# A change to a kernel

A Trainium2 kernel in Tile. Each change is traced through the code before it is run; then its result is given, and at the end why.

## The inputs

From the reference program:

~~~python
D_MODEL = 1024
BATCH = 1
SEQ = 512
DEPTH = 1
GRID_W = 64
CTX_LEN = 256
N_MIXERS = 4
EPS = 1e-6
N_MOD = 6
FNET_GROUPS = 4
FNET_GROUP_DIM = D_MODEL // FNET_GROUPS
NA_HEADS = 16
NA_HEAD_DIM = D_MODEL // NA_HEADS
NA_WIN_ROWS = 8
NA_WIN_COLS = 16
SG_CHUNK = 128
SG_GROUPS = 4
SG_DIM = D_MODEL
SG_GROUP_DIM = SG_DIM // SG_GROUPS
ATT_HEADS = 16
ATT_KV_HEADS = 4
ATT_GROUP = ATT_HEADS // ATT_KV_HEADS
ATT_HEAD_DIM = D_MODEL // ATT_HEADS
ATT_Q_BLOCK = 128
ROPE_THETA = 10000.0
FFN_DIM = 2816
FFN_CONV = 3
MIX_WIDTH = D_MODEL
RWKV_WIDTH = MIX_WIDTH // 2
POOL_WIDTH = MIX_WIDTH - RWKV_WIDTH
HEAD_SIZE = 64
N_HEADS = RWKV_WIDTH // HEAD_SIZE
D_DECAY_LORA = max(32, int(round(1.8 * RWKV_WIDTH ** 0.5 / 32)) * 32)
D_AAA_LORA = max(32, int(round(1.8 * RWKV_WIDTH ** 0.5 / 32)) * 32)
D_GATE_LORA = max(32, int(round(0.6 * RWKV_WIDTH ** 0.8 / 32)) * 32)
POOL_WINDOWS = (2, 4, 8, 16)
N_POOL_GROUPS = len(POOL_WINDOWS)
RWKV_COLS = sum(SPLIT_SIZES[:6])
def setup_inputs(seed=0):
    out = dict(first_inputs(seed))
    for name, value in second_inputs(seed + 1).items():
        if name != "x":
            out[name + "_2"] = value
    return out
def setup_inputs(seed=0):
    import zlib
    import numpy as np
    out = dict(_drawn_inputs(seed))
    spreads = {}
    factors = {'b_mod': 4.217,
     'g_norm_mix': 8.0,
     'g_norm_ffn': 7.515,
     'b_ffn_conv': 38.191,
     'w_lora_up_2': 7.835,
     'a0_2': 4.908,
     'ln_b_2': 8.0,
     'k_k_2': 3.08}
    for name, (base, spread) in spreads.items():
        noise = np.random.default_rng([zlib.crc32(name.encode()), seed]).standard_normal(out[name].shape)
        drawn = base * np.exp(spread * noise) if base else spread * noise
        out[name] = jnp.asarray(drawn.astype(out[name].dtype))
    for name, factor in factors.items():
        out[name] = (out[name] * factor).astype(out[name].dtype)
    return out
~~~

## The kernel

This version passes the check below. Parts that the changes do not touch are left out, as marked.

~~~python
import math
import numpy as np
import concourse.bass as bass
import concourse.tile as tile
from concourse import mybir
F32 = mybir.dt.float32
F32R = mybir.dt.float32r
F16 = mybir.dt.float16
AF = mybir.ActivationFunctionType
ALU = mybir.AluOpType
MULT, ADD, SUB = ALU.mult, ALU.add, ALU.subtract
P = 128
S = 512
D = 1024
KD = D // P
FF = 2816
NF = FF // P
THIRDS = ((0, 8), (8, 15), (15, 22))
NPAIR = 4
NCH = S // P
C0 = math.exp(-0.5)
FSCALE = 1.0 / math.sqrt(512.0 * 256.0)
_VEC = [
# ... lines 24 to 29 left out
_OFF = {}
# ... lines 31 to 34 left out
NV = _n
def _cols(v):
    return np.ascontiguousarray(np.reshape(v, (-1, P)).T)
def _blocks(w):
    k, m = w.shape
    return np.ascontiguousarray(w.reshape(k // P, P, m // P, P).transpose(2, 1, 0, 3)).reshape(m // P, P, k)
# ... lines 41 to 68 left out
_VP = np.concatenate([np.r_[j * P + 64:j * P + P, j * P:j * P + 64] for j in range(NPAIR)])
def _layout(inp):
# ... lines 71 to 81 left out
    def glu(g, u):
        return np.ascontiguousarray(np.stack([_blocks(g), _blocks(u)], axis=1))
# ... lines 84 to 96 left out
    parts = [w[:, 1536:1600], z64, w[:, 1600:1696], z32]
# ... lines 98 to 109 left out
    def put(name, v):
        o, n = _OFF[name]
        vec[:, o:o + n] = _cols(v)
# ... lines 113 to 121 left out
    put("nm", a["mix_norm_2"][0])
    put("n2", a["ffn2_norm_2"][0])
    put("nf", a["final_norm_2"])
    mu = a["mu_shift_2"][0]
# ... lines 126 to 136 left out
    put("gneps", np.full(P, 64e-5, f))
    sg = np.ones(P, f)
    sg[0] = -1.0
    put("sgn", sg)
    out["vec"] = vec
    out["lmat"], out["c32"], out["c16"] = _consts()
    return out
def _build(nc, tc, A, outT, tap=None):
    PSUM = bass.MemoryType.PSUM
    V, SC, G, PE = nc.vector, nc.scalar, nc.gpsimd, nc.tensor
    if tap is None:
        def tap(name, ap):
            pass
    def tt(out, a, b, op, eng=V):
        eng.tensor_tensor(out=out, in0=a, in1=b, op=op)
    def stt(out, a, s, b, op0, op1, eng=V):
        eng.scalar_tensor_tensor(out=out, in0=a, scalar=s, in1=b, op0=op0, op1=op1)
    def act(out, a, func, scale=1.0, bias=0.0):
        SC.activation(out=out, in_=a, func=func, scale=scale, bias=bias)
    pp_cm = tc.tile_pool(name="pp", bufs=1)
    pp = pp_cm.__enter__()
    wp_cm = tc.tile_pool(name="wp", bufs=2)
    wp = wp0 = wp_cm.__enter__()
    vec = pp.tile([P, NV], F32, name="vec")
    nc.sync.dma_start(out=vec, in_=A["vec"])
    def vc(name, j=0, n=1):
        o, w = _OFF[name]
        return vec[:, o + j:o + j + n]
    h = [pp.tile([P, S], F32, name=f"h{k}") for k in range(KD)]
    xh = [pp.tile([P, S], F32R, name=f"xh{k}") for k in range(KD)]
    xl = [pp.tile([P, S], F32R, name=f"xl{k}") for k in range(KD)]
    ones = pp.tile([P, P], F32, name="ones")
    V.memset(ones, 1.0)
    wsel = {"q": None, "n": 0}
    def wload(ap, n):
        wsel["n"] += 1
        wp = wp0 if wsel["q"] is None or wsel["n"] % 2 else wsel["q"]
        raw = wp.tile([P, 1024], F32, tag="raw", name="raw")
        nc.sync.dma_start(out=raw[:, :n], in_=ap)
        wh = wp.tile([P, 1024], F32R, tag="wh", name="wh")
        SC.copy(wh[:, :n], raw[:, :n])
        wl = wp.tile([P, 1024], F32R, tag="wl", name="wl")
        tt(wl[:, :n], raw[:, :n], wh[:, :n].bitcast(F32), SUB)
        return wh, wl
    def gemm(ps, w, ks, rh, rl, first, last, k0=0):
        wh, wl = w
        n = len(ks)
        for i, k in enumerate(ks):
            cs = slice((k0 + i) * P, (k0 + i + 1) * P)
            f, l = first and i == 0, last and i == n - 1
            PE.matmul(ps, wh[:, cs], rh[k], start=f, stop=False)
            PE.matmul(ps, wh[:, cs], rl[k], start=False, stop=False)
            PE.matmul(ps, wl[:, cs], rh[k], start=False, stop=l)
    def split(k, src, scale):
        act(xh[k], src, AF.Copy, scale=scale)
        stt(xl[k], src, scale, xh[k].bitcast(F32), MULT, SUB)
    class Stat:
        def __init__(self, pool, name, tags=("st_acc", "st_sq"), bufs=2):
            self.pool, self.name, self.n, self.tags, self.bufs = pool, name, 0, tags, bufs
            self.acc = pool.tile([P, S], F32, tag=tags[0], name=name + "_acc", **({} if bufs is None else {"bufs": bufs}))
            self.last = None
        def add(self, src, scale=1.0):
            if self.n == 0:
                act(self.acc, src, AF.Square, scale=scale)
            else:
                sq = self.pool.tile([P, S], F32, tag=self.tags[1], name="sq", **({} if self.bufs is None else {"bufs": self.bufs}))
                act(sq, src, AF.Square, scale=scale)
                if self.n == KD - 1:
                    self.last = sq
                else:
                    tt(self.acc, self.acc, sq, ADD, eng=G)
            self.n += 1
        def sums(self, psp, tag, bufs=None):
            ps = psp.tile([P, S], F32, tag=tag, name=self.name + "_ps", **({} if bufs is None else {"bufs": bufs}))
            PE.matmul(ps, ones, self.acc, start=True, stop=False)
            PE.matmul(ps, ones, self.last, start=False, stop=True)
            return ps
    def rstd(ps, out, tmp, scale=1.0 / D):
        act(tmp, ps, AF.Sqrt, scale=scale, bias=vc("eps"))
        V.reciprocal(out=out, in_=tmp)
    mods = {}
    cact = pp.tile([P, 8], F32, name="cact")
    def mod_steps(ci, pool, psp, ptag, pbufs, rawp):
        acc = pool.tile([P, D], F32, tag="macc", name=f"macc{ci}", bufs=2 if ci < 5 else 1)
        for k in range(KD):
            raw = rawp()
            nc.sync.dma_start(out=raw, in_=A["w_mod"][ci, k])
            if k == 0:
                act(acc, raw, AF.Copy, scale=cact[:, 0:1])
            else:
                stt(acc, raw, cact[:, k:k + 1], acc, MULT, ADD)
            yield
        m = pp.tile([P, 8], F32, name=f"mod{ci}")
        for hh in range(2):
            pm = psp.tile([P, 4, P], F32, tag=ptag, name="pm", **({} if pbufs is None else {"bufs": pbufs}))
            for j in range(4):
                cs = slice((hh * 4 + j) * P, (hh * 4 + j + 1) * P)
                PE.matmul(pm[:, j, 0:96], acc[:, cs], ones[:, 0:96], start=True, stop=True)
            tt(m[:, hh * 4:hh * 4 + 4], pm[:, :, 0], vc("b_mod", ci * 8 + hh * 4, 4), ADD)
        mods[ci] = m
        yield
    with tc.tile_pool(name="wqs", bufs=2) as wq, tc.tile_pool(name="sp", bufs=1) as sp, tc.tile_pool(name="ps0", bufs=4, space=PSUM) as psp:
        wsel["q"] = wq
        xab = sp.tile([P, 4, D], F32, name="xab")
        for i in (0, 2, 1, 3):
            nc.sync.dma_start(out=xab[:, i, :], in_=A["xab"][i])
        lm = sp.tile([P, 2, 1024], F32, name="lm")
        for i in range(2):
            nc.sync.dma_start(out=lm[:, i, :], in_=A["lmat"][i])
        act(cact, vc("c", 0, 8), AF.Silu)
        def mod_in(ci):
            return mod_steps(ci, sp, psp, "aux", 2, lambda: sp.tile([P, D], F32, tag="mraw", name="mraw", bufs=3))
        ssq = sp.tile([P, 4], F32, name="ssq")
        rs = sp.tile([P, 4], F32, name="rs")
        for i in range(4):
            junk = sp.tile([P, D], F32, tag="tb", name="junk", bufs=2)
            SC.activation(out=junk, in_=xab[:, i, :], func=AF.Square, accum_out=ssq[:, i:i + 1])
        act(rs, ssq, AF.Sqrt, scale=1.0 / D, bias=vc("eps"))
        V.reciprocal(out=rs, in_=rs)
        rsg = sp.tile([P, 1], F32, name="rsg")
        tt(rsg, rs[:, 2:3], vc("sgn"), MULT)
        xe = [sp.tile([P, D], F32, name=f"xe{i}") for i in range(2)]
        xo = [sp.tile([P, D], F32, name=f"xo{i}") for i in range(2)]
        xeo = sp.tile([P, D], F32, name="xeo")
        for i in range(2):
            tb = sp.tile([P, D], F32, tag="tb", name="tb", bufs=2)
            act(tb, xab[:, 2 + i, :], AF.Copy, scale=rs[:, 2 + i:3 + i])
            stt(xe[i], xab[:, i, :], rs[:, i:i + 1], tb, MULT, ADD)
            stt(xo[i], xab[:, i, :], rs[:, i:i + 1], tb, MULT, SUB)
            if i == 0:
                tb = sp.tile([P, D], F32, tag="tb", name="tb", bufs=2)
                act(tb, xab[:, 2, :], AF.Copy, scale=rsg)
                stt(xeo, xab[:, 0, :], rs[:, 0:1], tb, MULT, ADD)
        gs1 = sp.tile([P, 8], F32, name="gs1")
        sh1 = sp.tile([P, 8], F32, name="sh1")
        def mod_half(ci, gname, gs, sh):
            yield from mod_in(ci)
            m, hf = mods[ci], ci - 3 if ci > 2 else ci
            cs = slice(4 * hf, 4 * hf + 4)
            stt(gs[:, cs], m[:, 0:4], 1.0, vc(gname, 4 * hf, 4), ADD, MULT)
            V.tensor_copy(sh[:, cs], m[:, 4:8])
        for _ in mod_half(0, "g_mix", gs1, sh1):
            pass
        for g in range(4):
# ... lines 281 to 283 left out
            Z = []
            for t in range(2):
                ct = 2 * g + t
                cs = slice(ct * P, (ct + 1) * P)
                ps = psp.tile([P, S], F32, tag="mm", name="zps", bufs=6)
# ... lines 289 to 293 left out
                z = sp.tile([P, S], F32, tag="Z", name="Z", bufs=4)
# ... lines 295 to 297 left out
            for t in range(2):
                ct = 2 * g + t
                ps = psp.tile([P, S], F32, tag="mm", name="gps", bufs=6)
# ... lines 301 to 306 left out
                gsn = sp.tile([P, 255], F32, tag="gsn", name="gsn", bufs=2)
                SC.copy(gsn, ps[:, 257:512])
                F = sp.tile([P, S], F32, tag="F", name="F", bufs=2)
# ... lines 310 to 319 left out
        gs2 = pp.tile([P, 8], F32, name="gs2")
        sh2 = pp.tile([P, 8], F32, name="sh2")
        def later():
            yield from mod_in(2)
            yield from mod_half(3, "g_ffn", gs2, sh2)
            yield from mod_half(4, "g_ffn", gs2, sh2)
        lat = later()
        for _ in range(5):
            next(lat)
        st = Stat(sp, "s1")
        for m in range(KD):
            w = wload(A["fnet"][m], 1024)
            ps = psp.tile([P, S], F32, tag="mm", name="fps", bufs=6)
            gemm(ps, w, range(KD), xh, xl, True, True)
            for _ in range(4):
                next(lat, None)
# ... lines 336 to 339 left out
        tmp = sp.tile([P, S], F32, name="r1t")
        R = sp.tile([P, S], F32, name="r1")
        rstd(st.sums(psp, "aux", 2), R, tmp)
        for k in range(KD):
            zz = sp.tile([P, S], F32, tag="F", name="zz", bufs=2)
            tt(zz, h[k], R, MULT)
            z2 = sp.tile([P, S], F32, tag="Z", name="z2", bufs=4)
            act(z2, zz, AF.Identity, scale=gs2[:, k:k + 1], bias=sh2[:, k:k + 1])
            SC.copy(xh[k], z2)
            tt(xl[k], z2, xh[k].bitcast(F32), SUB)
            tap(f"z{k}", z2)
    def ffn(psp, fp, gu, dn, hidden, down_scale, post):
        ring = {}
        def emit_up(fs):
            ws, pss = {}, {}
            for f in fs:
                for i in range(2):
                    ws[f, i] = wload(A[gu][f, i], 1024)
                    pss[f, i] = psp.tile([P, S], F32, tag="mm", name=f"up{i}")
            if len(fs) == 1:
                steps = [range(KD)]
            else:
                steps = [range(KD - 1), [KD - 1]]
            for s in steps:
                for f in fs:
                    for i in range(2):
                        gemm(pss[f, i], ws[f, i], s, xh, xl, s[0] == 0, s[-1] == KD - 1, k0=s[0])
            for f in fs:
                hm = hidden(f, pss[f, 0], pss[f, 1])
                hh = fp.tile([P, S], F32R, tag="hmh", name="hmh", bufs=11)
                SC.copy(hh, hm)
                hl = fp.tile([P, S], F32R, tag="hml", name="hml", bufs=11)
                tt(hl, hm, hh.bitcast(F32), SUB)
                ring[f] = (hh, hl)
        nxt = 0
        for ti, (a, b) in enumerate(THIRDS):
            want = list(range(nxt, min(b + 1, NF)))
            if nxt == 0:
                emit_up(want[:2])
                want = want[2:]
            for f in want:
                emit_up([f])
            nxt = min(b + 1, NF)
            lastt = ti == len(THIRDS) - 1
            rh = {f: ring[f][0] for f in range(a, b)}
            rl = {f: ring[f][1] for f in range(a, b)}
            for m in range(KD):
                w = wload(A[dn][m, :, a * P:b * P], (b - a) * P)
                ps = psp.tile([P, S], F32, tag="mm", name="dps")
                gemm(ps, w, range(a, b), rh, rl, True, True)
                stt(h[m], ps, down_scale(m), h[m], MULT, ADD)
                if lastt:
                    post(m)
    R1 = pp.tile([P, S], F32, name="R1")
    with tc.tile_pool(name="wq0", bufs=2) as wq, tc.tile_pool(name="f0", bufs=1) as fp, tc.tile_pool(name="ps1", bufs=8, space=PSUM) as psp:
        wsel["q"] = wq
        def hidden0(f, pg, pu):
            t = fp.tile([P, S], F32, tag="cv", name="cv", bufs=2)
            act(t, pg, AF.Identity, scale=vc("cw1", f), bias=vc("cb", f))
            stt(t[:, 1:S], pg[:, 0:S - 1], vc("cw0", f), t[:, 1:S], MULT, ADD)
            stt(t[:, 0:S - 1], pg[:, 1:S], vc("cw2", f), t[:, 0:S - 1], MULT, ADD)
            s = fp.tile([P, S], F32, tag="sl", name="sl", bufs=2)
            act(s, t, AF.Silu)
            hm = fp.tile([P, S], F32, tag="hm", name="hm", bufs=2)
            tt(hm, s, pu, MULT)
            for _ in range(2):
                next(mod5, None)
            return hm
        mod5 = mod_steps(5, fp, psp, "mm", None, lambda: wq.tile([P, D], F32, tag="raw", name="mraw"))
        gfn = fp.tile([P, 8], F32, name="gfn")
        tt(gfn, vc("g_final", 0, 8), vc("n1", 0, 8), MULT)
        sa, sb = Stat(fp, "s2a"), Stat(fp, "s2b")
        def post0(m):
            split(m, h[m], gfn[:, m:m + 1])
            sa.add(h[m])
            sb.add(h[m], scale=vc("g_final", m))
        ffn(psp, fp, "gu0", "dn0", hidden0, lambda m: mods[5][:, m:m + 1], post0)
        tmp = fp.tile([P, S], F32, name="r2t")
        Ra = fp.tile([P, S], F32, name="r2a")
        rstd(sa.sums(psp, "mm"), Ra, tmp)
        Ra2 = fp.tile([P, S], F32, name="r2a2")
        tt(Ra2, Ra, Ra, MULT)
        tmp2 = fp.tile([P, S], F32, name="r2t2")
        tt(tmp2, sb.sums(psp, "mm"), Ra2, MULT)
        tmp3 = fp.tile([P, S], F32, name="r2t3")
        Rb = fp.tile([P, S], F32, name="r2b")
# ... lines 426 to 430 left out
    def glu_hidden(fp, R):
        def hidden(f, pg, pu):
            t = fp.tile([P, S], F32, tag="cv", name="cv", bufs=2)
            tt(t, pg, R, MULT)
            s = fp.tile([P, S], F32, tag="sl", name="sl", bufs=2)
            act(s, t, AF.Silu)
            u = fp.tile([P, S], F32, tag="uu", name="uu", bufs=2)
            tt(u, pu, R, MULT)
            hm = fp.tile([P, S], F32, tag="hm", name="hm", bufs=2)
            tt(hm, s, u, MULT, eng=G)
            return hm
        return hidden
    R2 = pp.tile([P, S], F32, name="R2")
    with tc.tile_pool(name="wq1", bufs=2) as wq, tc.tile_pool(name="f1", bufs=1) as fp, tc.tile_pool(name="ps2", bufs=8, space=PSUM) as psp:
        wsel["q"] = wq
        s3 = Stat(fp, "s3")
        def post1(m):
            split(m, h[m], vc("nm", m))
            s3.add(h[m])
        ffn(psp, fp, "gu1", "dn1", glu_hidden(fp, R1), lambda m: 0.5, post1)
        tmp = fp.tile([P, S], F32, name="r3t")
        rstd(s3.sums(psp, "mm"), R2, tmp)
        for k in range(KD):
            tap(f"x3_{k}", h[k])
    wsel["q"] = None
    dr_cm = tc.tile_pool(name="dr", bufs=1, space=bass.MemoryType.DRAM)
    dr = dr_cm.__enter__()
    hres = [dr.tile([P, S], F32, name=f"hres{k}") for k in range(KD)]
    for k in range(KD):
        nc.gpsimd.dma_start(out=hres[k], in_=h[k])
    with tc.tile_pool(name="rk", bufs=1) as rk, tc.tile_pool(name="ps3", bufs=1, space=PSUM) as psp:
        c32 = rk.tile([P, 704], F32, name="c32")
        nc.gpsimd.dma_start(out=c32, in_=A["c32"])
        c16 = rk.tile([P, 1024], F16, name="c16")
        nc.gpsimd.dma_start(out=c16, in_=A["c16"])
        sm = rk.tile([P, 1536], F32, name="sm")
# ... lines 467 to 471 left out
        om = rk.tile([P, 14], F32, name="om")
        o = _OFF["mu_g0"][0]
        V.tensor_scalar(out=om, in0=vec[:, o:o + 14], scalar1=-1.0, scalar2=1.0, op0=MULT, op1=ADD)
        omka = rk.tile([P, 4], F32, name="omka")
        V.tensor_scalar(out=omka, in0=vc("k_a", 0, 4), scalar1=-1.0, scalar2=1.0, op0=MULT, op1=ADD)
        Sb = [None] + [rk.tile([P, P], F32, name=f"S{i}") for i in (1, 2, 3)]
        for t in Sb[1:]:
            G.memset(t, 0.0)
        phis = [rk.tile([P, 2, P], F32, name=f"phi{i}") for i in range(2)]
        for t in phis:
            G.memset(t, 0.0)
        def T(tag, n=S, dt=F32, bufs=1):
            return rk.tile([P, n], dt, tag=tag, name=tag, bufs=bufs)
        def T4(tag, dt=F32, bufs=1):
            return rk.tile([P, NCH, P], dt, tag=tag, name=tag, bufs=bufs)
        def bank(tag):
            return psp.tile([P, S], F32, tag=tag, name=tag, bufs={"pj": 2, "mm": 4, "qq": 2}[tag])
        def ch(t):
            return t.rearrange("p (c n) -> p c n", c=NCH)
        def bc(m):
            return m.unsqueeze(1).to_broadcast([P, NCH, P])
        def mm4(ps, lhs, rhs):
            for c in range(NCH):
                PE.matmul(ps[:, c * P:(c + 1) * P], lhs(c), rhs(c), start=True, stop=True)
        def proj(mt):
            w = wload(A["win"][mt], 1024)
            ps = bank("pj")
            for k in range(KD):
                gemm(ps, w, [k], xh, xl, k == 0, k == KD - 1, k0=k)
                if k % 2:
                    yield
            return ps
        def shifted(mt, mi, tag, bufs=1):
            ps = yield from proj(mt)
            pr = T("praw", 520)
            G.memset(pr[:, 0:1], 0.0)
            tt(pr[:, 1:513], ps, R2, MULT)
            t = T("psh")
            act(t, pr[:, 0:512], AF.Copy, scale=vec[:, o + mi:o + mi + 1])
            out = T(tag, bufs=bufs)
            stt(out, pr[:, 1:513], om[:, mi:mi + 1], t, MULT, ADD)
            yield
            return out
        def lora(base, rhs, j, tag):
            ps = bank(tag)
            PE.matmul(ps, sm[:, base + j * P:base + (j + 1) * P], rhs, start=True, stop=True)
            return ps
        L = {}
        prep, mid = {}, {}
        ys = [None] * 8
        def p_stage(j):
            if j == 0:
# ... lines 524 to 527 left out
                act(L["sgm"], L["sgm"], AF.Sigmoid)
            ps = lora(0, L["th"], j, "qq")
            sg = T("sg")
            act(sg, ps, AF.Sigmoid, bias=vc("w0", j))
            ps = lora(512, L["g0"], j, "qq")
            a = T("a")
            act(a, ps, AF.Sigmoid, bias=vc("a0", j))
            yield
            cum = T("cum")
            for c in range(NCH):
                cs = slice(c * P, (c + 1) * P)
                V.tensor_tensor_scan(out=cum[:, cs], data0=ones, data1=sg[:, cs], initial=0.0, op0=MULT, op1=ADD)
            dl = rk.tile([P, NCH, 129], F32, tag="dl", name="dl")
            cumc = ch(cum)
            tt(dl[:, :, 1:129], cumc, cumc[:, :, 63:64].to_broadcast([P, NCH, P]), SUB)
            V.tensor_scalar(out=dl[:, :, 0:1], in0=cumc[:, :, 63:64], scalar1=-1.0, scalar2=None, op0=MULT)
            gm = rk.tile([P, 4], F32, tag="gm", name="gm", bufs=2)
            tt(gm[:, 0:3], dl[:, 0:3, 128], cumc[:, 1:4, 63], ADD)
            act(gm[:, 0:3], gm[:, 0:3], AF.Exp, scale=-C0)
            em = rk.tile([P, NCH, P], F32, tag="sg", name="em")
            act(em, dl[:, :, 1:129], AF.Exp, scale=C0)
            ep = dl
            act(ep, dl, AF.Exp, scale=-C0)
            yield
            k = yield from shifted(2 + 3 * j, 6 + j, "k")
            kk = T("kk")
            act(kk, k, AF.Copy, scale=vc("k_k", j))
            kq = T("cum")
            act(kq, k, AF.Square, scale=vc("k_k", j))
            ps = bank("qq")
            PE.matmul(ps, blk, kq, start=True, stop=True)
            V.tensor_scalar(out=kq, in0=ps, scalar1=1e-24, scalar2=None, op0=ALU.max)
            act(kq, kq, AF.Sqrt)
            V.reciprocal(out=kq, in_=kq)
            tt(kk, kk, kq, MULT)
            be = T("be")
            tt(be, kk, a, MULT, eng=G)
            tt(ch(be), ch(be), em, MULT, eng=G)
            kf = T("kf", bufs=2)
            act(kf, a, AF.Identity, scale=vc("k_a", j), bias=omka[:, j:j + 1])
            tt(kf, kf, k, MULT)
            ka = T("ka")
            tt(ch(ka), ch(kf), em, MULT, eng=G)
            al = kk
            tt(ch(al), ch(kk), ep[:, :, 0:128], MULT)
            yield
            r = yield from shifted(3 + 3 * j, 2 + j, "a")
# ... lines 575 to 581 left out
        def m_stage(j):
            d = prep[j]
            al, be, ka, rho, v, gm = d["al"], d["be"], d["ka"], d["rho"], d["v"], d["gm"]
            AR = rk.tile([P, NCH, 2, 2, P], F32, tag="AR", name="AR")
# ... lines 586 to 590 left out
            AQ = rk.tile([P, NCH, 2, 2, P], F32, tag="AQ", name="AQ")
            BQ = rk.tile([P, NCH, 2, 2, P], F32, tag="BQ", name="BQ")
# ... lines 593 to 614 left out
            vt, bt, kt = T("vt"), T("bt"), T("kt")
            def tokm(src, dst):
                ps = bank("mm")
                for c in range(NCH):
                    PE.transpose(ps[:, c * P:(c + 1) * P], src[:, c * P:(c + 1) * P], ident)
                if dst is not None:
                    SC.copy(dst, ps)
                else:
                    for hh in range(2):
                        q = slice(64 * hh, 64 * hh + 64)
                        SC.copy(rh[hh][:, :, q], ch(ps)[:, :, q])
            def gmat(hh):
                ps = bank("mm")
                mm4(ps, lambda c: BQ[:, c, hh, 0, :], lambda c: vt[:, c * P:(c + 1) * P])
                q = slice(64 - 64 * hh, 128 - 64 * hh)
                SC.mul(rh[hh][:, :, q], ch(ps)[:, :, q], -1.0)
# ... lines 631 to 633 left out
            for lev in range(1, 7):
# ... lines 635 to 648 left out
                for hh in range(2):
                    e = lambda t: t.rearrange("p c (n two b) -> p c n two b", two=2, b=b)
                    if lev < 6:
# ... lines 652 to 655 left out
                        ps2 = bank("mm")
                        for c in range(NCH):
                            PE.matmul(ps2[:, c * 64:(c + 1) * 64], xn[hh][:, c, :], e(TT[hh])[:, c, :, 1, :],
                                      start=True, stop=True)
                        pv = lambda t: t[:, 0:256].rearrange("p (c n b) -> p c n b", c=NCH, b=b)
                        tt(e(Tm[hh])[:, :, :, 0, :], e(Tm[hh])[:, :, :, 0, :], pv(ps), ADD)
                        tt(e(TT[hh])[:, :, :, 1, :], e(TT[hh])[:, :, :, 1, :], pv(ps2), ADD)
                    else:
                        ps2 = bank("mm")
                        mm4(ps2, lambda c: xn[hh][:, c, :], lambda c: TT[hh][:, c, :])
                        TT32[hh] = T4(f"TT32{hh}")
# ... lines 667 to 670 left out
            X = [None, None]
            for hh in range(2):
                ps = bank("mm")
                mm4(ps, lambda c: TT32[hh][:, c, :], lambda c: rh[hh][:, c, :])
                X[hh] = T4(f"X{hh}")
                SC.copy(X[hh], ch(ps))
                yield
            for it in range(1):
                rr = [None, None]
                for hh in range(2):
                    ps = bank("mm")
                    mm4(ps, lambda c: AQ[:, c, hh, 0, :], lambda c: X[hh][:, c, :])
                    rr[hh] = T4(f"rr{hh}")
                    tt(rr[hh], rh[hh], ch(ps), SUB)
                    yield
                for hh in range(2):
                    ps = bank("mm")
                    mm4(ps, lambda c: TT32[hh][:, c, :], lambda c: rr[hh][:, c, :])
                    tt(X[hh], X[hh], ch(ps), ADD)
                    yield
            y0 = T("y0", bufs=2)
            rt = rk.tile([P, 3, P], F32, tag="rt", name="rt", bufs=2)
            for hh in range(2):
                q, z = slice(64 * hh, 64 * hh + 64), slice(64 - 64 * hh, 128 - 64 * hh)
                ps = bank("mm")
                for c in range(NCH):
                    cs = slice(c * P, (c + 1) * P)
                    PE.matmul(ps[:, cs], X[hh][:, c, :], AQ[:, c, hh, 1, :], start=True, stop=False,
                              skip_group_check=True)
                    PE.matmul(ps[z, cs], vt[:, c * P + 64 - 64 * hh:c * P + 128 - 64 * hh], BQ[:, c, hh, 1, :],
                              start=False, stop=True, skip_group_check=True)
                tt(rt[q], ch(rho)[q, 1:4], ch(ps)[q, 1:4], SUB)
                SC.copy(y0[z], ps[z])
                yield
            phi = phis[j % 2]
            ps = bank("mm")
            psq = bank("mm")
            for c in (1, 2):
                for hh in range(2):
                    q = slice(64 * hh, 64 * hh + 64)
                    PE.matmul(ps[q, (c - 1) * 64:c * 64], X[hh][:, c, q], bt[:, c * P + 64 * hh:c * P + 64 * hh + 64],
                              start=True, stop=True)
            for c in range(3):
                for hh in range(2):
# ... lines 715 to 717 left out
                    PE.matmul(psq[q, c * 64:(c + 1) * 64], kt[:, kc], vt[:, c * P + 64 - 64 * hh:c * P + 128 - 64 * hh],
                              start=True, stop=False)
                    PE.matmul(psq[q, c * 64:(c + 1) * 64], bt[:, kc], X[hh][:, c, z], start=False, stop=True)
            for hh in range(2):
                q = slice(64 * hh, 64 * hh + 64)
                tt(phi[q, :, q], ident[q, q].unsqueeze(1).to_broadcast([64, 2, 64]),
                   ps[q, 0:128].rearrange("p (c n) -> p c n", c=2), SUB)
            psi = rk.tile([P, 3, 64], F32, tag="psi", name="psi", bufs=2)
            for c in range(3):
                act(psi[:, c, :], psq[:, c * 64:(c + 1) * 64], AF.Copy, scale=gm[:, c:c + 1])
            yield
            mid[j] = dict(y0=y0, rt=rt, phi=phi, psi=psi)
        def q_stage(j):
            d, e = prep[j], mid[j]
            rt, phi, psi, gm = e["rt"], e["phi"], e["psi"], d["gm"]
            yps = bank("qq")
            for c in range(3):
                ps = None
                if c > 0:
                    ps = bank("qq")
                    PE.matmul(ps[:, 0:P], phi[:, c - 1, :], Sb[c], start=True, stop=True)
                for hh in range(2):
                    q, z = slice(64 * hh, 64 * hh + 64), slice(64 - 64 * hh, 128 - 64 * hh)
                    if c == 0:
                        V.tensor_copy(Sb[1][q, z], psi[q, 0, :])
                    else:
                        stt(Sb[c + 1][q, z], ps[q, z], gm[q, c:c + 1], psi[q, c, :], MULT, ADD)
                PE.matmul(yps[:, c * P:(c + 1) * P], Sb[c + 1], rt[:, c, :], start=True, stop=True)
                yield
            y = e["y0"]
            tt(y[:, P:S], y[:, P:S], yps[:, 0:384], ADD)
            tap(f"yr{j}", y)
            ps = bank("qq")
            PE.matmul(ps, blk, y, start=True, stop=True)
            stt(y, ps, -1.0 / 64.0, y, MULT, ADD)
            yield
            yq = T("yq")
            act(yq, y, AF.Square)
            ps = bank("qq")
            PE.matmul(ps, blk, yq, start=True, stop=True)
            act(yq, ps, AF.Sqrt, scale=1.0 / 64.0, bias=vc("gneps"))
            V.reciprocal(out=yq, in_=yq)
            yield
            tt(y, y, yq, MULT)
            act(y, y, AF.Identity, scale=vc("ln_w", j), bias=vc("ln_b", j))
            brk = rk.tile([P, P], F32, tag="brk", name="brk")
            act(brk, blkx, AF.Copy, scale=vc("r_k", j))
            ps = bank("qq")
            PE.matmul(ps, brk, d["rkf"], start=True, stop=True)
            bv = T("yq")
            tt(bv, ps, d["v"], MULT)
            tt(y, y, bv, ADD, eng=G)
            yield
            ps = lora(1024, L["sgm"], j, "qq")
            yf = h[4 + j] if j < 3 else T("kk")
            tt(yf, y, ps, MULT)
            tap(f"yf{j}", yf)
            ys[j] = yf
            yield
        def pool_stage():
            wpl = wp.tile([P, 1024], F32, tag="raw", name="wpl")
            nc.sync.dma_start(out=wpl[:, 0:512], in_=A["wpool"])
            wpk = T("be")
            SC.copy(wpk, wpl[:, 0:512])
            for gi, win in enumerate((2, 4, 8, 16)):
                ps = yield from proj(14 + gi)
                cur = T("pw", 528, bufs=2)
                G.memset(cur[:, 0:16], 0.0)
                tt(cur[:, 16:528], ps, R2, MULT)
                pl = T("psh")
                G.tensor_scalar(out=pl, in0=cur[:, 16:528], scalar1=-1.0, scalar2=0.0, op0=MULT, op1=ADD)
                w = 1
                while w < win:
                    nx = T("pw", 528, bufs=2)
                    G.memset(nx[:, 0:16], 0.0)
                    tt(nx[:, 16:528], cur[:, 16:528], cur[:, 16 - w:528 - w], ADD, eng=G)
                    cur = nx
                    w *= 2
                stt(pl[:, 16:512], cur[:, 32:528], 1.0 / win, pl[:, 16:512], MULT, ADD)
                tt(cur[:, 16:32], cur[:, 16:32], cnt[:, gi * 16:gi * 16 + 16], MULT)
                tt(pl[:, 0:16], cur[:, 16:32], pl[:, 0:16], ADD)
                yield
                ps = bank("qq")
                PE.matmul(ps, wpk[:, gi * P:(gi + 1) * P], pl, start=True, stop=True)
                yf = h[gi]
                act(yf, ps, AF.Copy, scale=vc("pool_scale", gi))
                tap(f"yf{4 + gi}", yf)
                ys[4 + gi] = yf
                yield
            for k in (4, 5, 6, 7):
                ysplit(k)
                yield
        def ysplit(k):
            src = ys[k]
            SC.copy(xh[k], src)
            tt(xl[k], src, xh[k].bitcast(F32), SUB)
            m = k - 4 if k >= 4 else k + 4
            nc.gpsimd.dma_start(out=h[m], in_=hres[m])
        s4 = Stat(rk, "s4", ("sg", "cum"), None)
        def wout_stage():
            for m in range(KD - 1):
                w = wload(A["wout"][m], 1024)
                ps = bank("pj")
                for i, k in enumerate((4, 5, 6, 7, 0, 1, 2)):
                    gemm(ps, w, [k], xh, xl, i == 0, i == 6, k0=k)
                    if i % 2:
                        yield
                tt(h[m], h[m], ps, ADD)
                yield
        def wout_tail():
            w7 = wload(A["wout"][7], 1024)
            ps7 = bank("mm")
            gemm(ps7, w7, [4, 5, 6, 7], xh, xl, True, False, k0=4)
            gemm(ps7, w7, [0, 1, 2], xh, xl, False, False, k0=0)
            w = [wp.tile([P, 1024], F32R, tag=t, name="w3" + t) for t in ("wh", "wl")]
            raw = wp.tile([P, 1024], F32, tag="raw", name="raw3")
            nc.sync.dma_start(out=raw.rearrange("p (m n) -> p m n", m=8),
                              in_=A["wout"][:, :, 384:512].rearrange("m p n -> p m n"))
            SC.copy(w[0], raw)
            tt(w[1], raw, w[0].bitcast(F32), SUB)
            ysplit(3)
            for m in range(KD):
                if m < KD - 1:
                    ps = bank("mm")
                    gemm(ps, w, [3], xh, xl, True, True, k0=m)
                else:
                    ps = ps7
                    gemm(ps, w, [3], xh, xl, False, True, k0=m)
                tt(h[m], h[m], ps, ADD)
                s4.add(h[m])
            for m in (0, 1, 2, 4, 5, 6, 3, 7):
                split(m, h[m], vc("n2", m))
                tap(f"x4_{m}", h[m])
        def drive(main, *fill):
            fill = [[g, r, 0.0] for g, r in fill]
            for _ in main:
                for f in fill:
                    f[2] += f[1]
                    while f[2] >= 1.0 and f[0] is not None:
                        f[2] -= 1.0
                        if next(f[0], "end") == "end":
                            f[0] = None
            for f in fill:
                if f[0] is not None:
                    for _ in f[0]:
                        pass
        drive(p_stage(0))
        for j in range(NPAIR):
            fills = [(p_stage(j + 1) if j < 3 else pool_stage(), 0.6)]
            if j > 0:
                fills.insert(0, (q_stage(j - 1), 0.4))
            drive(m_stage(j), *fills)
        for k in (0, 1, 2):
            ysplit(k)
        drive(wout_stage(), (q_stage(3), 0.5))
        wout_tail()
        tmp = T("psh")
        rstd(s4.sums(psp, "mm", 4), R1, tmp)
    dr_cm.__exit__(None, None, None)
    with tc.tile_pool(name="wq2", bufs=2) as wq, tc.tile_pool(name="f2", bufs=1) as fp, tc.tile_pool(name="ps4", bufs=8, space=PSUM) as psp:
        wsel["q"] = wq
        s5 = Stat(fp, "s5")
        def post2(m):
            s5.add(h[m])
        ffn(psp, fp, "gu2", "dn2", glu_hidden(fp, R1), lambda m: 0.5, post2)
        tmp = fp.tile([P, S], F32, name="r5t")
        R5 = fp.tile([P, S], F32, name="r5")
        rstd(s5.sums(psp, "mm"), R5, tmp)
        for k in range(KD):
            ot = fp.tile([P, S], F32, tag="ot", name="ot", bufs=8)
            stt(ot, h[k], vc("nf", k), R5, MULT, MULT)
            eng = nc.sync if k % 2 == 0 else nc.scalar
            eng.dma_start(out=outT[k], in_=ot)
    wp_cm.__exit__(None, None, None)
    pp_cm.__exit__(None, None, None)
def kernel(**inputs):
    import concourse.bacc as bacc
    from concourse.bass_utils import run_bass_kernel_spmd
    arrays = _layout(inputs)
    nc = bacc.Bacc("TRN2", target_bir_lowering=False, num_devices=1)
    A = {k: nc.dram_tensor("in_" + k, v.shape, mybir.dt.from_np(v.dtype), kind="ExternalInput").ap()
         for k, v in arrays.items()}
    outT = nc.dram_tensor("out_0", (KD, P, S), F32, kind="ExternalOutput").ap()
    with tile.TileContext(nc) as tc:
        _build(nc, tc, A, outT)
    r = run_bass_kernel_spmd(nc, [{"in_" + k: v for k, v in arrays.items()}], core_ids=[0])
    got = r.results[0]["out_0"]
    return np.ascontiguousarray(np.reshape(got, (D, S)).T)[None]
~~~

## The check

Each version is built for the chip and then run in the instruction-level simulator with its race detector on. The run must end, and the outputs must be finite and agree with the reference within bounds. A version can fail by a data race, a semaphore race, a deadlock, NaN or inf, wrong values, a read of memory that it has not written, or a refusal by the build. The simulator fills memory that was never written with NaN and refuses most reads of bytes that still belong to an earlier tile. Tile gives a tile its slot at its first write; tiles of one tag take their slots in the order in which the code first writes them, while other ready work may be reordered; a deadlock over slots is found when the kernel is built.

## Change 1, to the kernel above

~~~diff
--- before.py
+++ after.py
@@ -155,7 +155,7 @@
         SC.activation(out=out, in_=a, func=func, scale=scale, bias=bias)
     pp_cm = tc.tile_pool(name="pp", bufs=1)
     pp = pp_cm.__enter__()
-    wp_cm = tc.tile_pool(name="wp", bufs=2)
+    wp_cm = tc.tile_pool(name="wp", bufs=3)
     wp = wp0 = wp_cm.__enter__()
     vec = pp.tile([P, NV], F32, name="vec")
     nc.sync.dma_start(out=vec, in_=A["vec"])
@@ -235,8 +235,7 @@
             tt(m[:, hh * 4:hh * 4 + 4], pm[:, :, 0], vc("b_mod", ci * 8 + hh * 4, 4), ADD)
         mods[ci] = m
         yield
-    with tc.tile_pool(name="wqs", bufs=2) as wq, tc.tile_pool(name="sp", bufs=1) as sp, tc.tile_pool(name="ps0", bufs=4, space=PSUM) as psp:
-        wsel["q"] = wq
+    with tc.tile_pool(name="sp", bufs=1) as sp, tc.tile_pool(name="ps0", bufs=4, space=PSUM) as psp:
         xab = sp.tile([P, 4, D], F32, name="xab")
         for i in (0, 2, 1, 3):
             nc.sync.dma_start(out=xab[:, i, :], in_=A["xab"][i])
@@ -356,10 +355,7 @@
                 for i in range(2):
                     ws[f, i] = wload(A[gu][f, i], 1024)
                     pss[f, i] = psp.tile([P, S], F32, tag="mm", name=f"up{i}")
-            if len(fs) == 1:
-                steps = [range(KD)]
-            else:
-                steps = [range(KD - 1), [KD - 1]]
+            steps = [[k] for k in range(KD)] if fs[0] == 0 else [range(KD)]
             for s in steps:
                 for f in fs:
                     for i in range(2):
@@ -375,8 +371,8 @@
         for ti, (a, b) in enumerate(THIRDS):
             want = list(range(nxt, min(b + 1, NF)))
             if nxt == 0:
-                emit_up(want[:2])
-                want = want[2:]
+                emit_up(want[:1])
+                want = want[1:]
             for f in want:
                 emit_up([f])
             nxt = min(b + 1, NF)
@@ -477,7 +473,7 @@
         Sb = [None] + [rk.tile([P, P], F32, name=f"S{i}") for i in (1, 2, 3)]
         for t in Sb[1:]:
             G.memset(t, 0.0)
-        phis = [rk.tile([P, 2, P], F32, name=f"phi{i}") for i in range(2)]
+        phis = [rk.tile([P, 2, P], F32, name="phi")]
         for t in phis:
             G.memset(t, 0.0)
         def T(tag, n=S, dt=F32, bufs=1):
@@ -503,7 +499,7 @@
             return ps
         def shifted(mt, mi, tag, bufs=1):
             ps = yield from proj(mt)
-            pr = T("praw", 520)
+            pr = T("praw", 528)
             G.memset(pr[:, 0:1], 0.0)
             tt(pr[:, 1:513], ps, R2, MULT)
             t = T("psh")
@@ -537,7 +533,7 @@
             for c in range(NCH):
                 cs = slice(c * P, (c + 1) * P)
                 V.tensor_tensor_scan(out=cum[:, cs], data0=ones, data1=sg[:, cs], initial=0.0, op0=MULT, op1=ADD)
-            dl = rk.tile([P, NCH, 129], F32, tag="dl", name="dl")
+            dl = T("dl", 528)[:, 0:516].rearrange("p (c n) -> p c n", c=NCH)
             cumc = ch(cum)
             tt(dl[:, :, 1:129], cumc, cumc[:, :, 63:64].to_broadcast([P, NCH, P]), SUB)
             V.tensor_scalar(out=dl[:, :, 0:1], in0=cumc[:, :, 63:64], scalar1=-1.0, scalar2=None, op0=MULT)
@@ -688,8 +684,8 @@
                     mm4(ps, lambda c: TT32[hh][:, c, :], lambda c: rr[hh][:, c, :])
                     tt(X[hh], X[hh], ch(ps), ADD)
                     yield
-            y0 = T("y0", bufs=2)
-            rt = rk.tile([P, 3, P], F32, tag="rt", name="rt", bufs=2)
+            y0 = T("y0")
+            rt = rk.tile([P, 3, P], F32, tag="rt", name="rt")
             for hh in range(2):
                 q, z = slice(64 * hh, 64 * hh + 64), slice(64 - 64 * hh, 128 - 64 * hh)
                 ps = bank("mm")
@@ -702,7 +698,7 @@
                 tt(rt[q], ch(rho)[q, 1:4], ch(ps)[q, 1:4], SUB)
                 SC.copy(y0[z], ps[z])
                 yield
-            phi = phis[j % 2]
+            phi = phis[0]
             ps = bank("mm")
             psq = bank("mm")
             for c in (1, 2):
@@ -722,7 +718,7 @@
                 q = slice(64 * hh, 64 * hh + 64)
                 tt(phi[q, :, q], ident[q, q].unsqueeze(1).to_broadcast([64, 2, 64]),
                    ps[q, 0:128].rearrange("p (c n) -> p c n", c=2), SUB)
-            psi = rk.tile([P, 3, 64], F32, tag="psi", name="psi", bufs=2)
+            psi = rk.tile([P, 3, 64], F32, tag="psi", name="psi")
             for c in range(3):
                 act(psi[:, c, :], psq[:, c * 64:(c + 1) * 64], AF.Copy, scale=gm[:, c:c + 1])
             yield
@@ -781,14 +777,14 @@
             SC.copy(wpk, wpl[:, 0:512])
             for gi, win in enumerate((2, 4, 8, 16)):
                 ps = yield from proj(14 + gi)
-                cur = T("pw", 528, bufs=2)
+                cur = T("praw", 528)
                 G.memset(cur[:, 0:16], 0.0)
                 tt(cur[:, 16:528], ps, R2, MULT)
                 pl = T("psh")
                 G.tensor_scalar(out=pl, in0=cur[:, 16:528], scalar1=-1.0, scalar2=0.0, op0=MULT, op1=ADD)
                 w = 1
                 while w < win:
-                    nx = T("pw", 528, bufs=2)
+                    nx = T("dl" if w in (1, 4) else "praw", 528)
                     G.memset(nx[:, 0:16], 0.0)
                     tt(nx[:, 16:528], cur[:, 16:528], cur[:, 16 - w:528 - w], ADD, eng=G)
                     cur = nx
@@ -809,45 +805,55 @@
                 yield
         def ysplit(k):
             src = ys[k]
-            SC.copy(xh[k], src)
-            tt(xl[k], src, xh[k].bitcast(F32), SUB)
+            if k >= 4:
+                yh[k], yl[k] = xh[k - 4], xl[k - 4]
+            else:
+                yh[k] = T(("be", "ka", "k", "praw")[k], (S, S, S, 528)[k], dt=F32R)[:, 0:S]
+                yl[k] = T(("sg", "cum", "a", "psh")[k], dt=F32R)
+            SC.copy(yh[k], src)
+            tt(yl[k], src, yh[k].bitcast(F32), SUB)
             m = k - 4 if k >= 4 else k + 4
             nc.gpsimd.dma_start(out=h[m], in_=hres[m])
-        s4 = Stat(rk, "s4", ("sg", "cum"), None)
+        yh, yl = {}, {}
+        def wcat(parts):
+            raw = wp.tile([P, 1024], F32, tag="raw", name="wraw")
+            n = 0
+            for ap, shape in parts:
+                w = int(np.prod(shape))
+                nc.sync.dma_start(out=raw[:, n:n + w].rearrange("p (m n) -> p m n", m=shape[0]), in_=ap)
+                n += w
+            wh = wp.tile([P, 1024], F32R, tag="wh", name="wh")
+            SC.copy(wh[:, :n], raw[:, :n])
+            wl = wp.tile([P, 1024], F32R, tag="wl", name="wl")
+            tt(wl[:, :n], raw[:, :n], wh[:, :n].bitcast(F32), SUB)
+            return wh, wl
+        W = A["wout"]
+        acc = {}
         def wout_stage():
-            for m in range(KD - 1):
-                w = wload(A["wout"][m], 1024)
-                ps = bank("pj")
+            for m in range(6):
+                w = wload(W[m], 1024)
+                acc[m] = bank("mm" if m < 4 else "pj")
                 for i, k in enumerate((4, 5, 6, 7, 0, 1, 2)):
-                    gemm(ps, w, [k], xh, xl, i == 0, i == 6, k0=k)
-                    if i % 2:
-                        yield
-                tt(h[m], h[m], ps, ADD)
-                yield
+                    gemm(acc[m], w, [k], yh, yl, i == 0, False, k0=k)
+                    yield
         def wout_tail():
-            w7 = wload(A["wout"][7], 1024)
-            ps7 = bank("mm")
-            gemm(ps7, w7, [4, 5, 6, 7], xh, xl, True, False, k0=4)
-            gemm(ps7, w7, [0, 1, 2], xh, xl, False, False, k0=0)
-            w = [wp.tile([P, 1024], F32R, tag=t, name="w3" + t) for t in ("wh", "wl")]
-            raw = wp.tile([P, 1024], F32, tag="raw", name="raw3")
-            nc.sync.dma_start(out=raw.rearrange("p (m n) -> p m n", m=8),
-                              in_=A["wout"][:, :, 384:512].rearrange("m p n -> p m n"))
-            SC.copy(w[0], raw)
-            tt(w[1], raw, w[0].bitcast(F32), SUB)
-            ysplit(3)
+            w = wcat([(W[6:8, :, 512:1024].rearrange("m p n -> p m n"), (2, 512))])
+            w3 = wcat([(W[0:6, :, 384:512].rearrange("m p n -> p m n"), (6, 128))])
+            w67 = wcat([(W[6:8, :, 0:512].rearrange("m p n -> p m n"), (2, 512))])
+            for m in (6, 7):
+                acc[m] = bank("qq")
+                gemm(acc[m], w, [4, 5, 6, 7], yh, yl, True, False, k0=4 * (m - 6))
+            s4 = Stat(rk, "s4", ("rho", "v"), 2)
             for m in range(KD):
-                if m < KD - 1:
-                    ps = bank("mm")
-                    gemm(ps, w, [3], xh, xl, True, True, k0=m)
+                if m < 6:
+                    gemm(acc[m], w3, [3], yh, yl, False, True, k0=m)
                 else:
-                    ps = ps7
-                    gemm(ps, w, [3], xh, xl, False, True, k0=m)
-                tt(h[m], h[m], ps, ADD)
+                    gemm(acc[m], w67, [0, 1, 2, 3], yh, yl, False, True, k0=4 * (m - 6))
+                tt(h[m], h[m], acc[m], ADD)
+                split(m, h[m], vc("n2", m))
                 s4.add(h[m])
-            for m in (0, 1, 2, 4, 5, 6, 3, 7):
-                split(m, h[m], vc("n2", m))
                 tap(f"x4_{m}", h[m])
+            rstd(s4.sums(psp, "mm", 4), R1, R1)
         def drive(main, *fill):
             fill = [[g, r, 0.0] for g, r in fill]
             for _ in main:
@@ -870,9 +876,8 @@
         for k in (0, 1, 2):
             ysplit(k)
         drive(wout_stage(), (q_stage(3), 0.5))
+        ysplit(3)
         wout_tail()
-        tmp = T("psh")
-        rstd(s4.sums(psp, "mm", 4), R1, tmp)
     dr_cm.__exit__(None, None, None)
     with tc.tile_pool(name="wq2", bufs=2) as wq, tc.tile_pool(name="f2", bufs=1) as fp, tc.tile_pool(name="ps4", bufs=8, space=PSUM) as psp:
         wsel["q"] = wq
~~~

### Trace

1. Hunks in order.
 - `wp` goes from 2 to 3 buffers (tags `raw`, `wh`, `wl`, 4 KiB per slot).
 - The first phase loses `wqs`, and `wsel["q"]` stays None there.
 - `emit_up` runs f=0 in single-k steps, and the first call takes `want[:1]`.
 - There is one `phi` tile instead of two. `praw` is 528 wide. `dl` is a view of a 528-wide tile.
 - `y0`, `rt` and `psi` drop to one buffer.
 - The pool stage uses `praw` and `dl` in place of `pw`.
 - `ysplit` writes `yh`/`yl`: xh/xl[0..3] for k>=4, recycled tags for k<4.
 - `wcat` is new, and `wout_stage` and `wout_tail` are rewritten: eight accumulators in `mm` (4), `pj` (2) and `qq` (2).
 - `s4` takes tags `rho` and `v`. `rstd` runs in place on R1. `ysplit(3)` moves before the tail.

2. Weights in phase one. With `wsel["q"]` None, `wp = wp0 if wsel["q"] is None or ...` always picks `wp0`, so no name is missing. The FFN phases set `wsel["q"] = wq` themselves, and `None` is restored before `rk`. The phase shrinks by 24 KiB and grows by 12 KiB.

3. Space in the last FFN phase, in bytes per partition. `pp`: h, xh, xl 49152, ones 512, small tiles about 288, R1 and R2 4096, `vec` about 1000 (NV is left out). `wp`: 3·3·4096 = 36864. `wq2`: 24576. `f2`: cv, sl, uu, hm 16384, hmh and hml 2·11·2048 = 45056, Stat 8192, r5t and r5 4096, ot 16384, so 90112. The sum is about 206600 against about 208 KiB = 212992, leaving roughly 6 KiB. The Trainium skill's SBUF page gives that usable figure for trn2. `f0` and `f1` are smaller.

4. Space in `rk`. Growth is 12288 in `wp` plus under 100 bytes. Savings are phi 1024, pw 4224, y0 2048, rt 1536, psi 768, so 9600. The net is about +2.8 KiB. Several m_stage and p_stage tiles are left out, so the total cannot be formed; it remains an open risk.

5. `emit_up`. For f=0, s=[0]: `first` is `s[0] == 0`, k0=0. A middle step s=[3] has both flags false, k0=3. s=[7] has `last` true. The two i's sit in separate `mm` banks, so no start clears the other's bits. Then f=1..8 use `[range(KD)]`. Nine hidden tiles fit in 11 buffers. `mod5` gets two steps per f and needs nine, so mods[5] exists by f=4, before `down_scale`. This closes.

6. `phi` shared: could m_stage(j) overwrite it before q_stage(j-1) reads it in code order? q reads it in its first three yields. At rate 0.4 these have run by main yield 8. The write `tt(phi[q, :, q], ...)` stands after the solve levels, four X and rr pairs and the y0 loop. The printed pairs alone give eight yields (X 2, rr 2, X update 2, y0 2) on top of the levels and gmat, partly left out. At the eighth the third q step has been driven, so the reads come first; Tile then orders the write. The off-diagonal zeros are never overwritten.

7. `y0`, `rt`, `psi` with one slot. y0(j) waits for q_stage(j-1)'s last read, `tt(yf, y, ps, MULT)`. Could that wait on y0(j)? q needs `qq` banks, `yq`, `brk`, L and prep[j-1]. Its `qq` order interleaves with p_stage(j+1), whose `qq` uses are lora and the kk norm. Those need `sg`, `a`, `k`, `cum`, and not anything written after y0(j). For j=3 the pool's `qq` matmul needs `wpk = T("be")`, hence the last read of be(3); `bt`, its transposed copy, is what the late lines read, so the printed late code does not hold be. The be readers in lines 586 to 614 precede y0. No cycle appears.

8. Pool chain. gi=3: cur in praw; w=1 writes dl reading praw; w=2 writes praw after praw's readers (the `pl` tensor_scalar and the w=1 add); w=4 writes dl; w=8 writes praw. Each slot's readers precede the next tile of its tag in code. For gi=0 the end is dl, and gi=1 starts in praw, whose readers are finished. Columns 0:16 are zeroed and 16:528 written, and the read `16 - w` is at least 8. p_stage(3), the last earlier user of dl and praw, is drained by `drive` before the pool starts.

9. `dl` view: 516 = 4·129, so `rearrange` gives [P,4,129]. Column 0 and 1:129 of each chunk are written before the Exp over the whole view. No unwritten byte is read.

10. `ysplit` targets. k>=4 writes xh[0..3] after `proj(14..17)`, the last readers of the normalized input. k=0,1,2 take be/sg, ka/cum, k/a after m_stage(3). Does q_stage(3) still need those? It reads `d["v"]`, `d["rkf"]`, gm, y0, rt, phi and psi. Where rkf lives is left out; had it been in `a`, the write of yl[2] would wait for q_stage(3), which needs nothing from wout, so no cycle would result. k=3 takes praw/psh after the pool, and its source kk is finished since `drive` drains q_stage(3).

11. Accumulators. m=0..3 take all four `mm`, m=4,5 both `pj`; q_stage(3) uses only `qq`. m=6,7 then take both `qq`. One open group per bank, so the `first_mm` bank-wide clear that the Trainium skill's PSUM page describes hits no other group. Starts: only i==0, and the tail passes first False for closing pieces. `s4.sums` takes an `mm` bank released by `tt(h[m], h[m], acc[m], ADD)`.

12. Weight indices. `W[0:6, :, 384:512]` is k=3 of m; column m·128 matches `k0=m`, the last at 640:768 of 768 written. For m=7, `k0=4` gives columns 512:1024 in both `w` and `w67`, matching (2,512). Three wh/wl pairs live at once fit three slots, and each raw is free after its two reads.

13. Aliasing in the tail. `split(0)` overwrites xh[0] = yh[4]. The last reads, `gemm(acc[m], w, [4, 5, 6, 7], ...)` for m=6,7, come before the loop, so the write is ordered after them. Inside the loop m=6,7 use only yh[0..3], in `rk` tiles.

14. `s4` on rho and v, two buffers: the tags' original creation is left out. Their prior readers, m_stage(3) and q_stage(3), are done. The sq tiles rotate with each add a backward dependency. `rstd(..., R1, R1)` has Sqrt write R1 and the reciprocal rewrite it elementwise; R1's FFN readers finished earlier.

15. Forecast: a pass. The riskiest new access is the reuse of xh[0..3] as yh[4..7] and their rewriting by `split`, closed by the m=6,7 gemm standing before the loop. The residual doubt is the `rk` space total and the hidden rho and v allocations.

Verdict before the run: it passes the check (chance of passing: 82 in 100).

### Result

The version passed the check.

## Why change 1 passed

A near version deadlocked:

~~~text
DeadlockException: Deadlock detected!
Tile kk_8744 (needed by I-8746, InstTensorCopy from kernel.py::813) is waiting for a slot of tag 'kk' (without tag= or offset=, a tile's tag is its name) of pool 'rk' (bufs=1); all of that tag's slots are held by kk_8630.
Tile wh_8975 (needed by I-8976, InstTensorCopy from kernel.py::177) is waiting for a slot of tag 'wh' (without tag= or offset=, a tile's tag is its name) of pool 'wp' (bufs=3); all of that tag's slots are held by wh_8757, wh_8763, wh_8901.
[cut]
~~~

From that version to this one:

~~~diff
--- before.py
+++ after.py
@@ -809,5 +809,5 @@
                 yh[k], yl[k] = xh[k - 4], xl[k - 4]
             else:
-                yh[k] = T(("be", "ka", "k", "kk")[k], dt=F32R)
+                yh[k] = T(("be", "ka", "k", "praw")[k], (S, S, S, 528)[k], dt=F32R)[:, 0:S]
                 yl[k] = T(("sg", "cum", "a", "psh")[k], dt=F32R)
             SC.copy(yh[k], src)
~~~

`ysplit(3)` is the easiest place to break. `q_stage(3)` puts its result in `T("kk")`, so `src = ys[3]` holds the only slot of tag `kk`. In the near version `yh[3]` is also `T("kk")`. `SC.copy(yh[k], src)` must then write a new `kk` tile while reading the old one, and `tt(yl[k], src, ...)` reads it again. The old slot is released only after those reads, so the first write waits for itself. The message names this pair: `kk_8744`, needed by an `InstTensorCopy`, waits for `kk_8630` with `bufs=1`.

The `wh_8975` wait is likely a consequence: `w3` and `w67` feed gemms that need `yh[3]`, so their slots cannot be released.

This version takes `("be", "ka", "k", "praw")[k]`, so source and destination lie in different tags. The last `praw` and `psh` tiles belong to `pool_stage`, drained by `drive` before `ysplit(3)`, and nothing that releases them needs `yh[3]`. The width 528 matches the tag's other tiles and `[:, 0:S]` cuts the view to 512. The earlier kernel copied into the permanent `xh[3]`, so no slot was asked for.

The deciding rule, that a slot is held until its tile's last access, comes from the code and the message.

On a chip. No chip run of this version is shown, and a pass in the simulator leaves that open.

The trace in hindsight. The forecast was right. Step 10 came nearest: it names `praw`/`psh` as destination and `kk` as source, but closes because `drive` drains `q_stage(3)`. It never asks whether the copy's two tiles share a slot, which is what the near version shows.

Step 4, "about +2.8 KiB": 12288 + 64 - 9600 is 2752 bytes, 2.7 KiB, before any growth from `s4` asking two buffers of `rho` and `v`. Step 6, "four X and rr pairs": the code has three, X, rr and the X update, six yields, then two for y0.

Steps 7, 10 and 14 rest partly on left-out lines. The pass settles for the build and simulator the open `rk` space and the `rho` and `v` allocations.

To carry over. When a split or copy moves its destination from a permanent tile into a recycled single-buffer tag, check that the source does not already occupy that tag, and that no release of the slot depends on the new tile.
